# A change to a kernel

A Trainium2 kernel in raw Bass. Each change is traced through the code before it is run; then its result is given, and at the end why.

## The inputs

From the reference program:

~~~python
D_MODEL = 1024
BATCH = 1
SEQ = 1024
DEPTH = 2
EPS = 1e-6
Q_BLOCK = 128
HEAD_DIM = 64
MIX_WIDTH = D_MODEL
A_V = 2 * HEAD_DIM
A_WIDTH = MIX_WIDTH // 2
A_HEADS = A_WIDTH // A_V
B_WINDOWS = (2, 4, 8, 16)
B_GROUPS = len(B_WINDOWS)
B_WIDTH = MIX_WIDTH - A_WIDTH
B_GROUP_DIM = B_WIDTH // B_GROUPS
EVEN_IN = 2 * (2 * A_HEADS * HEAD_DIM) + A_WIDTH + B_WIDTH
C_WIDTH = MIX_WIDTH // 2
CONV_W = 3
D_WIDTH = MIX_WIDTH - C_WIDTH
D_HEADS = D_WIDTH // HEAD_DIM
D_BRANCHES = ((128, 1), (512, 4), (2048, 16))
ODD_IN = 3 * C_WIDTH + 3 * D_WIDTH
D_FF = -(-8 * D_MODEL // (3 * 256)) * 256
N_EVEN = (DEPTH + 1) // 2
N_ODD = DEPTH // 2
kernel_name = "hybrid_diffattn_pool_shortconv_dilated"
_drawn_inputs = setup_inputs
def setup_inputs(seed: int = 0) -> dict:
    key = jax.random.key(seed)
    ks = jax.random.split(key, 24)
    f32 = jnp.float32
    def nrm(k, shape, scale):
        return jax.random.normal(k, shape, f32) * scale
    return {
        "x": nrm(ks[0], (BATCH, SEQ, D_MODEL), 1.0),
        "norm_mix": 1.0 + nrm(ks[1], (DEPTH, D_MODEL), 0.05),
        "norm_ffn": 1.0 + nrm(ks[2], (DEPTH, D_MODEL), 0.05),
        "ev_w_in": nrm(ks[3], (N_EVEN, D_MODEL, EVEN_IN), D_MODEL ** -0.5),
        "ev_w_out": nrm(ks[4], (N_EVEN, MIX_WIDTH, D_MODEL), MIX_WIDTH ** -0.5),
        "ev_q_gain": 1.0 + nrm(ks[5], (N_EVEN, HEAD_DIM), 0.05),
        "ev_k_gain": 1.0 + nrm(ks[6], (N_EVEN, HEAD_DIM), 0.05),
        "ev_lambda_q1": nrm(ks[7], (N_EVEN, HEAD_DIM), 0.1),
        "ev_lambda_k1": nrm(ks[8], (N_EVEN, HEAD_DIM), 0.1),
        "ev_lambda_q2": nrm(ks[9], (N_EVEN, HEAD_DIM), 0.1),
        "ev_lambda_k2": nrm(ks[10], (N_EVEN, HEAD_DIM), 0.1),
        "ev_subln_gain": 1.0 + nrm(ks[11], (N_EVEN, A_V), 0.05),
        "ev_pool_w": nrm(ks[12], (N_EVEN, B_GROUPS, B_GROUP_DIM, B_GROUP_DIM), B_GROUP_DIM ** -0.5),
        "ev_pool_scale": 1.0 + nrm(ks[13], (N_EVEN, B_WIDTH), 0.1),
        "od_w_in": nrm(ks[14], (N_ODD, D_MODEL, ODD_IN), D_MODEL ** -0.5),
        "od_w_out": nrm(ks[15], (N_ODD, MIX_WIDTH, D_MODEL), MIX_WIDTH ** -0.5),
        "od_conv_w": nrm(ks[16], (N_ODD, CONV_W, C_WIDTH), CONV_W ** -0.5),
        "od_q_gain": 1.0 + nrm(ks[17], (N_ODD, HEAD_DIM), 0.05),
        "od_k_gain": 1.0 + nrm(ks[18], (N_ODD, HEAD_DIM), 0.05),
        "ffn_w_gate": nrm(ks[19], (DEPTH, D_MODEL, D_FF), D_MODEL ** -0.5),
        "ffn_w_up": nrm(ks[20], (DEPTH, D_MODEL, D_FF), D_MODEL ** -0.5),
        "ffn_w_down": nrm(ks[21], (DEPTH, D_FF, D_MODEL), D_FF ** -0.5),
    }
def setup_inputs(seed=0):
    import zlib
    import numpy as np
    out = dict(_drawn_inputs(seed))
    spreads = {}
    factors = {'ev_lambda_k1': 170.816,
     'ev_lambda_q2': 6.904,
     'ev_lambda_k2': 8.0,
     'od_q_gain': 8.0,
     'od_k_gain': 8.0,
     'ev_lambda_q1': 64.0}
    for name, (base, spread) in spreads.items():
        noise = np.random.default_rng([zlib.crc32(name.encode()), seed]).standard_normal(out[name].shape)
        drawn = base * np.exp(spread * noise) if base else spread * noise
        out[name] = __import__('jax').numpy.asarray(drawn.astype(out[name].dtype))
    for name, factor in factors.items():
        out[name] = (out[name] * factor).astype(out[name].dtype)
    return out
~~~

## The kernel

This version passes the check below. Parts that the changes do not touch are left out, as marked.

~~~python
from contextlib import ExitStack
import numpy as np
import concourse.bass as bass
from concourse import mybir
F32 = mybir.dt.float32
F32R = mybir.dt.float32r
BF16 = mybir.dt.bfloat16
ALU = mybir.AluOpType
ACT = mybir.ActivationFunctionType
AX_X = mybir.AxisListType.X
P = 128
TOK = 1024
D = 1024
NT = TOK // P
KC = D // P
HALF = 512
FF = 2816
FC = FF // P
FG = FC // 2
EPS = 1e-6
MASKED = -1.0e30
HD = 64
UNITS = 4
POOL_W = (2, 4, 8, 16)
BRANCHES = ((128, 1), (512, 4), (2048, 16))
LAMBDA_INIT = 0.2
# ... lines 27 to 43 left out
    def __init__(self, eng, sem):
        self.eng, self.sem, self.n, self.reg = eng, sem, 0, 0
    def did(self, ins):
        ins.then_inc(self.sem, 1)
        self.n += 1
    def wait(self):
        self.eng.wait_ge(self.sem, self.reg + self.n if not isinstance(self.reg, int) else self.n)
    def link(self, ins):
        self.did(ins)
        self.wait()
def trunk(nc, a, out):
    ctx = ExitStack()
    with ctx:
        base = (nc.sbuf_base + 31) // 32 * 32
        names = {}
        def at(name, shape, dt, offset):
            size = int(np.prod(shape[1:])) * (2 if dt == BF16 else 4)
            names[name] = (offset, size)
            return nc.alloc_sbuf_tensor_at(name, shape, dt, offset=base + offset)
        KB = 1024
# ... lines 64 to 67 left out
        X = at("X", [P, NT, D], F32, oX)
        HH = at("HH", [P, KC, TOK], F32R, oHH)
        HL = at("HL", [P, KC, TOK], F32R, oHL)
# ... lines 71 to 74 left out
        Y = at("Y", [P, NT, HALF], F32, oA)
# ... lines 76 to 79 left out
        OUT_W = ((WOh, WOl), (WDh, WDl))
        U = at("U", [P, 4, TOK], F32, oB)
        HIDh = at("HIDh", [P, 4, TOK], F32R, oC)
        HIDl = at("HIDl", [P, 4, TOK], F32R, oC + 16 * KB)
        WVh = [at("WVh0", [P, 4, HALF], F32R, oC + 8 * KB), at("WVh1", [P, 4, HALF], F32R, oB)]
        WVl = [at("WVl0", [P, 4, HALF], F32R, oC + 24 * KB), at("WVl1", [P, 4, HALF], F32R, oB + 8 * KB)]
        QK = at("QK", [P, 2 * UNITS, TOK], F32, oC)
        V = at("V", [P, NT, HALF], F32, oV)
        RG = at("RG", [P, 2, KC, P], F32, oRG)
        SQ = [at(f"SQ{b}", [P, HALF], F32, oRG + 2 * KB * b) for b in range(2)]
        QN = [at(f"QN{b}", [P, HALF], F32, oRG + 4 * KB + 2 * KB * b) for b in range(2)]
        QST = [at(f"QST{m}", [P, TOK], F32R, oRG + 4 * KB * m) for m in range(2)]
        RD = at("RD", [P, 2, D], F32, oRD)
        RV = at("RV", [P, 4, HALF], F32, oRD)
        RVB = at("RVB", [P, 4, HALF], F32, oRG)
        RVS = (RV, RVB)
        RQ = [at(f"RQ{b}", [P, 2, HALF], F32, oRD + 4 * KB * b) for b in range(2)]
        T0 = at("T0", [P, TOK], F32, oT)
        T1 = at("T1", [P, TOK], F32, oT + 4 * KB)
        DIST = at("DIST", [P, TOK], F32, oT)
        MASK = at("MASK", [P, TOK], F32, oT + 4 * KB)
        GB = at("GB", [P, D], F32, oK)
        JUNK = at("JUNK", [P, D], BF16, oK + 4 * KB)
        PW = at("PW", [P, 4, P], F32, oK + 4 * KB)
        IDN = at("IDN", [P, P], F32, oK + 6 * KB)
        so = [oK + 6 * KB + 512]
        def small(name, n):
            t = at(name, [P, n], F32, so[0])
            so[0] += (4 * n + 31) // 32 * 32
            return t
        K1 = [[at(f"K1{b}{m}", [P, TOK], F32R, oHH + 16 * KB * b + 4 * KB * m) for m in range(2)] for b in range(2)]
        K2 = [[at(f"K2{b}{m}", [P, TOK], F32R, oHH + 16 * KB * b + 8 * KB + 4 * KB * m) for m in range(2)] for b in range(2)]
        BIAS = [at(f"BIAS{m}", [P, TOK], F32, oHL + 4 * KB * m) for m in range(2)]
        PT = [at(f"PT{m}", [P, TOK], F32, oHL + 8 * KB + 4 * KB * m) for m in range(2)]
        PR = [[at(f"PR{m}{b}", [P, TOK], F32, oHL + 16 * KB + 8 * KB * m + 4 * KB * b) for b in range(2)] for m in range(2)]
        YJ = at("YJ", [P, P], F32, oHL + 12 * KB)
        SM = small("SM", 16 + 64)
        SSQ = small("SSQ", NT)
        MSQ = small("MSQ", NT)
        RST = small("RST", NT)
        QSS = small("QSS", 2 * 8)
        QMS = small("QMS", 2 * 8)
        QRS = small("QRS", 2 * 8)
        COLS = small("COLS", 21)
        GQ, CW, PSC, SUBG = COLS[:, 0:4], COLS[:, 4:16], COLS[:, 16:20], COLS[:, 20:21]
        EXPO = small("EXPO", 8)
        EPSP = small("EPSP", 8)
        NMX = small("NMX", 4)
        DEN = small("DEN", 4)
        RDN = small("RDN", 4)
        SCB = small("SCB", 2)
        YSS = small("YSS", 32)
        YRS = small("YRS", 32)
        LM = small("LM", 6)
        LV = at("LV", [P, 4, HD], F32, oV)
        LJ = at("LJ", [P, HD], F32, oV + 2 * KB)
        assert base + so[0] <= nc.sbuf_top, (base + so[0], nc.sbuf_top)
        PS = ctx.enter_context(nc.psum_tensor("PS", [P, 8 * HALF], F32))
        def bank(b, n=1):
            return PS[:, b * HALF:(b + n) * HALF]
        def sem(name):
            return ctx.enter_context(nc.semaphore(name))
        def sems(name, n=2):
            return [sem(f"{name}{i}") for i in range(n)]
        X_PARTS = ((0, 1), (1, 2), (2, 4), (4, 8))
        X_PART = [q for q, (t0, t1) in enumerate(X_PARTS) for _t in range(t0, t1)]
# ... lines 146 to 158 left out
        ht_done = sem("ht_done")
        wv_raw, wv_hi, wv_lo = sems("wv_raw"), sem("wv_hi"), sem("wv_lo")
        v_pe, v_out = sem("v_pe"), sem("v_out")
        ja_raw = [sems("ja_raw0"), sems("ja_raw1")]
# ... lines 163 to 199 left out
        V_COL = (1024, 2560)
        QK_COL = (0, 1536)
        JOBS = ([1536 + P * j for j in range(4)],
                [o + P * j for j in range(4) for o in (512, 1024, 0)])
        OUT_ORDER = ((2, 3, 0, 1), (0, 1, 2, 3))
        OUT_BANKS = 2 * NT
        STACK = [(K1, 0, 0, TOK), (K1, 1, 0, TOK)] + [(QST, m, c0, c1) for c0, c1 in ((0, 256), (256, TOK)) for m in range(2)]
        STACK0 = [(into, m, c0, c1) for into, c0, c1 in ((K1, 0, HALF), (QST, 0, HALF), (K1, HALF, TOK), (QST, HALF, TOK))
                  for m in range(2)]
        STACKS = len(STACK)
        LAYER_STACKS = len(STACK0) + UNITS * STACKS
        def stacks_before(L, u):
            return LAYER_STACKS * L + len(STACK0) - STACKS + STACKS * u
        def halves(m):
            rows = (slice(0, HD), slice(HD, P))
            return rows[m], rows[1 - m]
        def stack(step, b, u):
            into, m, c0, c1 = step
            own, other = halves(m)
            dst = into[b][m] if into is K1 else into[m]
            row = UNITS + u if into is K1 else u
            return QK[own, row, c0:c1], dst[own, c0:c1], dst[other, c0:c1]
        TURNS = [(m, i, c) for i in range(NT) for m in range(2) for c in range(i // 4 + 1)]
        def turn_bank(L, m, i, c):
            return bank(4 + c) if L == 0 else bank(4 + TURNS.index((m, i, c)) % 3)
        def weighed(L, m, i):
            return bank(6 + i % 2)[:, 0:P] if L == 0 else bank(7)[:, 0:HD]
        def norm_banks(n, t):
            b = 2 * (t % 2) + (4 if n % 2 == 1 and t >= NT - 2 else 0)
            return bank(b, 2)
        def last_ready(eng, n, t):
            if n == 0:
                eng.wait_ge(x_in[X_PART[t]], 16)
            elif n % 2 == 1:
                eng.wait_ge(od_add[n // 2], 4 + 3 * OUT_BANKS + 2 * t + 2)
            else:
                eng.wait_ge(fd_add[n // 2 - 1], 4 + (FG - 1) * OUT_BANKS + 2 * t + 2)
        block = ctx.enter_context(nc.Block())
        @block.sync
        def _(sp):
            def gain(n):
                sp.dma_start(GB[:], gains[n].broadcast_to([P, D])).then_inc(gain_in[n], 16)
            xv = a["x"][0].rearrange("(t p) d -> p t d", p=P)
            def load_x(q):
                t0, t1 = X_PARTS[q]
                sp.dma_start(X[:, t0:t1, :], xv[:, t0:t1, :]).then_inc(x_in[q], 16)
            load_x(0)
            load_x(1)
            gain(0)
            for L in range(2):
                wi = w_in[L][0].rearrange("(k p) n -> p k n", p=P)
                for h in range(2):
                    if L == 1:
                        if h == 0:
                            sp.wait_ge(wd_lo[0], FG)
                        else:
                            sp.wait_ge(w_lo[0], FC)
                    sp.dma_start(RVS[h][:], wi[:, 4 * h:4 * h + 4, V_COL[L]:V_COL[L] + HALF]).then_inc(wv_raw[h], 16)
                    if L == 0 and h == 0:
                        load_x(2)
                if L == 0:
                    load_x(3)
                    for j, nm in enumerate(("ev_lambda_q1", "ev_lambda_k1", "ev_lambda_q2", "ev_lambda_k2")):
                        sp.dma_start(LV[:, j, :], a[nm].broadcast_to([P, HD])).then_inc(lam_in, 16)
                sp.wait_ge(wv_lo, 2 * L + 2)
                for j, col in enumerate(JOBS[L]):
                    if j >= 2:
                        sp.wait_ge(ja_lo[L], j - 1)
                    elif L == 1:
                        sp.wait_ge(w_lo[0], FC)
                    sp.dma_start(RG[:, j % 2], wi[:, :, col:col + P]).then_inc(ja_raw[L][j % 2], 16)
                sp.wait_ge(wv_lo, 2 * L + 2)
                for s in range(2):
                    for q in range(4):
# ... lines 274 to 304 left out
                def load_gu(c):
                    sp.dma_start(RG[:, 0], wgv[:, :, bass.ds(c * P, P)]).then_inc(gu_raw[L], 16)
                    sp.dma_start(RG[:, 1], wuv[:, :, bass.ds(c * P, P)]).then_inc(gu_raw[L], 16)
                def load_gu_next(c):
                    sp.wait_ge(w_lo[L], c)
                    load_gu(c)
                def load_wd(g):
                    sp.wait_ge(wd_lo[L], g)
                    sp.dma_start(RD[:], wdv[bass.ds(g, 1)].rearrange("o p r n -> p (o r) n")).then_inc(wd_raw[L], 16)
# ... lines 314 to 340 left out
            sp.wait_ge(out_done, 16 * NT)
        @block.gpsimd
        def _(pool):
            nc.gpsimd.memset(IDN[:], 0.0).then_inc(idn_ok, 1)
            nc.gpsimd.memset(EXPO[:], -0.5).then_inc(idn_ok, 1)
            nc.gpsimd.memset(EPSP[:], P * EPS).then_inc(idn_ok, 1)
            pool.wait_ge(idn_ok, 3)
            nc.gpsimd.affine_select(out=IDN[:], in_=IDN[:], compare_op=ALU.not_equal, fill=1.0, base=0,
                                    pattern=[[-1, P]], channel_multiplier=1).then_inc(idn_ok, 1)
            def norm_power(n):
                for t in range(NT):
                    pool.wait_ge(ms_done, NT * n + t + 1)
                    nc.gpsimd.tensor_tensor(RST[:, t:t + 1], MSQ[:, t:t + 1], EXPO[:, 0:1], ALU.pow).then_inc(rs_done, 1)
            for L in range(2):
                norm_power(2 * L)
                with pool.Fori(0, NT) as i:
                    for b in range(2):
                        pool.wait_ge(qk_ms, 2 * NT * L + 2 * i + b + 1)
                        nc.gpsimd.tensor_tensor(QRS[:, 8 * b:8 * b + 8], QMS[:, 8 * b:8 * b + 8], EXPO[:, 0:8],
                                                ALU.pow).then_inc(qk_rs, 1)
                with pool.Fori(0, 2) as it:
                    for b in range(2):
                        for k in range(STACKS):
                            n = stacks_before(L, 2 * it + b + 1) + k
                            src, hi, lo = stack(STACK[k], 1 - b, 2 if b else 2 * it + 1)
                            pool.wait_ge(stack_hi, n + 1)
                            pool.wait_ge(stack_lo, n)
                            nc.gpsimd.tensor_tensor(lo, src, hi.bitcast(F32), ALU.subtract).then_inc(stack_lo, 1)
                        if L == 0:
                            g = 16 * it + 8 * b
                            sums = YSS[:, bass.ds(g, NT)]
                            pool.wait_ge(y_sq, g + NT)
                            pool.wait_ge(stack_lo, n + 1)
                            nc.gpsimd.tensor_tensor(sums, sums, EPSP[:], ALU.add).then_inc(y_ms, 1)
                            pool.wait_ge(y_ms, 2 * it + b + 1)
                            nc.gpsimd.tensor_tensor(YRS[:, bass.ds(g, NT)], sums, EXPO[:, 0:NT], ALU.pow).then_inc(y_rs, 1)
                            pool.wait_ge(y_rs, 2 * it + b + 1)
                norm_power(2 * L + 1)
        @block.tensor
        def _(pe):
            def mm3(dst, lh, ll, rh, rl, first, last):
                pe.matmul(dst, lh, rh, start=first, stop=False)
                pe.matmul(dst, lh, rl, start=False, stop=False)
                return pe.matmul(dst, ll, rh, start=False, stop=last)
            def columns(wh, wl, b0, halves=(0, 1), ks=range(KC)):
                for n in halves:
                    for k in ks:
                        ts = slice(HALF * n, HALF * n + HALF)
                        last = mm3(bank(b0 + n), wh[:, k, :], wl[:, k, :], HH[:, k, ts], HL[:, k, ts], k == 0, k == KC - 1)
                return last
            def norm_transpose(n, t):
                pe.wait_ge(hn_done, NT * n + t + 1)
                if n % 2 == 1 and t >= NT - 2:
                    pe.wait_ge(od_add[n // 2], 4 + 4 * OUT_BANKS)
                elif t >= 2:
                    pe.wait_ge(ht_done, NT * n + t - 1)
                src = (T0, T1)[t % 2]
                for k in range(KC):
                    last = pe.transpose(norm_banks(n, t)[:, P * k:P * k + P], src[:, P * k:P * k + P], IDN[:])
                last.then_inc(tp_done, 1)
            def value_tile(L, t):
                pe.wait_ge(ht_done, NT * (2 * L) + t + 1)
                if t >= 4:
                    pe.wait_ge(v_out, NT * L + t - 3)
                for k in range(KC):
                    if t == 0 and k % 4 == 0:
                        pe.wait_ge(wv_lo, 2 * L + k // 4 + 1)
                    wh, wl = WVh[k // 4][:, k % 4, :], WVl[k // 4][:, k % 4, :]
                    ts = slice(P * t, P * t + P)
                    last = mm3(bank(4 + t % 4), HH[:, k, ts], HL[:, k, ts], wh, wl, k == 0, k == KC - 1)
                last.then_inc(v_pe, 1)
            def down_tile(lh, ll, ck, wh, wl, t, n0, done, added):
                ts = slice(P * t, P * t + P)
                for n in range(2):
                    pe.wait_ge(added, n0 + 2 * t + n + 1)
                    cs = slice(HALF * n, HALF * n + HALF)
                    for r in range(2):
                        last = mm3(bank(4 + n + 2 * (t % 2)), lh[:, ck + r, ts], ll[:, ck + r, ts], wh[:, r, cs], wl[:, r, cs],
                                   r == 0, r == 1)
                    last.then_inc(done, 1)
            def score(L, m, b, g, i):
                pe.wait_ge(s_mx[m][L], g + i + 1)
                keys = P * (i + 1)
                for c0 in range(0, keys, HALF):
                    c1 = min(keys, c0 + HALF)
                    q, dst = QST[m][:, P * i:P * i + P], PS[:, 1024 * m + c0:1024 * m + c1]
                    pe.matmul(dst, q, K1[b][m][:, c0:c1], start=True, stop=False)
                    last = pe.matmul(dst, q, K2[b][m][:, c0:c1], start=False, stop=True)
                last.then_inc(s_pe[m][L], 1)
            def turn(L, m, g, h, i):
# ... lines 431 to 434 left out
                for c in range(i // 4 + 1):
                    if L == 1 and TURNS.index((m, i, c)) >= 3:
                        m0, i0, c0 = TURNS[TURNS.index((m, i, c)) - 3]
                        if c0 == 0:
                            pe.wait_ge(t_ea[m0][1], g + i0 + 1)
# ... lines 440 to 445 left out
            def weigh(L, m, u, g, h, i):
                pe.wait_ge(t_ea[m][L], g + i + 1)
                if L == 1 and i >= 4:
                    pe.wait_ge(t_ed[m][1], h + i - 3)
                if L == 0:
# ... lines 451 to 461 left out
                for f in (t_pe[0][L], t_pe[1][L], o_ok[0][L], o_ok[1][L]):
                    pe.sem_inc(f, 2)
                for f in (od_add[L], fd_add[L]):
                    pe.sem_inc(f, 4)
                pe.sem_inc(bank_free[L], NT)
            pe.wait_ge(idn_ok, 4)
            for L in range(2):
                if L == 0:
                    for t in range(NT + 2):
                        if t < NT:
                            norm_transpose(0, t)
                        if t >= 2:
                            value_tile(0, t - 2)
                else:
                    pe.wait_ge(hid_lo[0], FC)
                    pe.wait_ge(wd_lo[0], FG)
                    pe.wait_ge(mul_ok[0], FC)
                    for t in range(NT + 2):
                        if t < NT:
                            down_tile(HIDh, HIDl, 0, WOh, WOl, t, (FG - 1) * OUT_BANKS, fd_pe[0], fd_add[0])
                        if t == NT:
                            pe.wait_ge(fd_add[0], 4 + FG * OUT_BANKS)
                        if t >= NT:
                            value_tile(1, t - NT)
                        if t >= 2:
                            norm_transpose(2, t - 2)
                    for t in range(2, NT):
                        value_tile(1, t)
                pe.wait_ge(ht_done, NT * (2 * L) + NT)
                pe.wait_ge(v_out, NT * L + NT)
# ... lines 492 to 498 left out
                with pe.Fori(0, 2) as s:
                    def qk_turn(t):
                        pe.wait_ge(qk_n, 2 * NT * L + NT * s + t + 1)
                        for j in range(4):
                            last = pe.transpose(bank(t)[:, P * j:P * j + P], QN[t % 2][:, P * j:P * j + P], IDN[:])
                        last.then_inc(qk_tp, 1)
                    for q in range(4):
                        pe.wait_ge(wq_lo, 8 * L + 4 * s + q + 1)
                        for t in range(NT):
                            if q == 0:
                                pe.wait_ge(bank_free[L], NT * s + t + 1)
                                if t < 2 * pairs:
                                    pe.wait_ge(ja_free[L][t // 2], 1 + 2 * per // pairs)
                            ts = slice(P * t, P * t + P)
                            for r in range(2):
                                last = mm3(bank(t), HH[:, 2 * q + r, ts], HL[:, 2 * q + r, ts], WQh[q % 2][:, r, :], WQl[q % 2][:, r, :],
                                           q == 0 and r == 0, q == 3 and r == 1)
                            if q == 3:
                                last.then_inc(qk_pe, 1)
# ... lines 518 to 533 left out
                with pe.Fori(0, 2) as it:
                    for b in range(2):
# ... lines 536 to 544 left out
                        for i in range(NT):
                            if i == L:
                                pe.wait_ge(stack_lo, stacks + STACKS)
                            if i == 2 + L and b == 0:
                                pe.wait_ge(staged_rest, 64 * L + 64)
                            if L == 0:
# ... lines 551 to 587 left out
                for g in range(4):
# ... lines 589 to 597 left out
                    for t in range(NT):
                        down_tile(HH, HL, 2 * pair, *OUT_W[g % 2], t, g * OUT_BANKS, od_pe[L], od_add[L])
                        if g == 0 and t in ((1, 3, 5, 7), (3, 7))[L]:
                            turn_y(t // 2 if L == 0 else 2 + t // 4)
                        if g == 3 and t >= 2:
                            norm_transpose(n, t - 2)
                n = 2 * L + 1
                def gate_up(c, p):
                    pe.wait_ge(w_lo[L], c + 1)
                    columns(WGh[p][:, 0], WGl[p][:, 0], 0)
                    columns(WGh[p][:, 1], WGl[p][:, 1], 2).then_inc(gu_pe[L], 1)
                def down_half(grp, s, s_mod):
                    if s_mod % 2 == 0:
                        pe.wait_ge(hid_lo[L], 2 * grp + 2)
                        pe.wait_ge(wd_lo[L], grp + 1)
                    wh, wl = (WOh, WOl) if isinstance(grp, int) and grp == FG - 1 else (WDh, WDl)
                    for t in range(4 * (s_mod % 2), 4 * (s_mod % 2) + 4):
                        down_tile(HIDh, HIDl, 2 * (s_mod // 2 % 2), wh, wl, t, grp * OUT_BANKS, fd_pe[L], fd_add[L])
# ... lines 616 to 646 left out
        def _(act):
            act.dma_start(SM[:], a["small"]).then_inc(const_in, 16)
            act.dma_start(COLS[:], a["columns"]).then_inc(const_in, 16)
            def copy(dst, src, **kw):
                return nc.scalar.activation(dst, src, ACT.Copy, **kw)
            def norm_square(n, t):
                last_ready(act, n, t)
                if NT * n + t > 0:
                    act.wait_ge(sq_done, NT * n + t)
                nc.scalar.activation(JUNK[:], X[:, t, :], ACT.Square, accum_out=SSQ[:, t:t + 1]).then_inc(sq_done, 1)
            def norm_hi(n, t):
                act.wait_ge(tp_done, NT * n + t + 1)
                src = norm_banks(n, t).rearrange("p (k c) -> p k c", c=P)
                copy(HH[:, :, P * t:P * t + P], src).then_inc(hh_done, 1)
            def value_out(L, t):
                act.wait_ge(v_pe, NT * L + t + 1)
                copy(V[:, t, :], bank(4 + t % 4)).then_inc(v_out, 1)
            def split_v(L, h):
                act.wait_ge(wv_raw[h], 16 * (L + 1))
                if L == 1:
                    act.wait_ge(fd_pe[0], (FG - 1) * OUT_BANKS)
                copy(WVh[h][:], RVS[h][:]).then_inc(wv_hi, 1)
            def split_job(L, j):
                act.wait_ge(ja_raw[L][j % 2], 16 * (j // 2 + 1))
                if j >= 2:
                    act.wait_ge(ja_pe[L], j - 1)
                elif L == 1:
                    act.wait_ge(gu_pe[0], FC)
                copy(WGh[0][:, j % 2], RG[:, j % 2]).then_inc(ja_hi[L], 1)
            def split_qk(L, r):
                act.wait_ge(wq_raw[L][r % 2], 16 * (r // 2 + 1))
                if r < 2:
                    act.wait_ge(ja_pe[L], len(JOBS[L]) - 1 + r)
                elif (r - 2) % 4 == 3:
                    act.wait_ge(qk_pe, 2 * NT * L + NT * ((r - 2) // 4 + 1))
                else:
                    act.wait_ge(wq_pe[L], 3 * ((r - 2) // 4) + (r - 2) % 4 + 1)
                copy(WQh[r % 2][:], RQ[r % 2][:]).then_inc(wq_hi, 1)
            for L in range(2):
                n = 2 * L
                for t in range(NT + 3):
                    if t >= 3:
                        norm_hi(n, t - 3)
                    if t < NT:
                        norm_square(n, t)
                    if t in ((0, 1), (3, NT))[L]:
                        split_v(L, t // NT if L else t)
                    if L == 0 and t == 6:
                        act.wait_ge(lam_sum, 2)
                        nc.scalar.activation(LM[:, 2:4], LM[:, 0:2], ACT.Exp).then_inc(lam_exp, 1)
                    if t in ((4, 6), (NT + 1, NT + 2))[L]:
                        split_job(L, (t - 4) // 2 if L == 0 else t - NT - 1)
                    if L == 0 and t >= 6:
                        value_out(0, t - 6)
                for t in range(NT - 3 if L == 0 else 0, NT):
                    value_out(L, t)
                jobs = len(JOBS[L])
                for j in range(jobs):
                    if j == jobs - 1:
                        split_qk(L, 0)
                    act.wait_ge(ja_pe[L], j + 1)
                    if L == 0:
                        if j > 0:
                            act.wait_ge(uc_done, j)
# ... lines 711 to 718 left out
                def qk_out(s, t):
                    act.wait_ge(qk_tp, 2 * NT * L + NT * s + t + 1)
                    dst = QK[:, 4 * s:4 * s + 4, P * t:P * t + P]
                    c = 2 * L + s
                    copy(dst, bank(t).rearrange("p (j c) -> p j c", c=P), scale=GQ[:, c:c + 1]).then_inc(bank_free[L], 1)
                def stack_high(step, b, u):
                    src, hi, _lo = stack(step, b, u)
                    copy(hi, src).then_inc(stack_hi, 1)
                act.wait_ge(consts_ok, 3)
                for s in range(2):
# ... lines 729 to 739 left out
                    for t in range(NT - 5, NT):
                        qk_out(s, t)
                        if s == 1 and t in (4, 5):
                            act.wait_ge(bank_free[L], 8 + NT + 4)
                            stack_high(STACK0[t - 4], 0, 0)
# ... lines 745 to 755 left out
                        def expo(m, i):
                            act.wait_ge(s_mx[m][L], g + i + 2)
                            c = m + 2 * (i % 2)
                            pr = PR[m][i % 2][:, 0:P * (i + 1)]
                            nc.scalar.activation(pr, pr, ACT.Exp, bias=NMX[:, c:c + 1], scale=-1.0,
                                                 accum_out=DEN[:, c:c + 1]).then_inc(s_ex[m][L], 1)
                        def turned(m, i):
                            act.wait_ge(t_pe[m][L], g + i + 3)
                            w = P * (i + 1) if L == 0 else min(HALF, P * (i + 1))
                            src = PS[:, 4 * HALF:4 * HALF + w] if L == 0 else turn_bank(1, m, i, 0)[:, 0:w]
                            copy(PT[m][:, 0:w], src).then_inc(t_ea[m][L], 1)
                        def scaled(i):
                            act.wait_ge(o_pe[0][0], g + i + 1)
                            c = 2 * (i % 2)
                            act.wait_ge(o_ok[0][0], g + i + 2)
                            nc.scalar.activation(YJ[:], weighed(0, 0, i), ACT.Square, scale=RDN[:, c:c + 1],
                                                 accum_out=YSS[:, bass.ds(g + i, 1)]).then_inc(y_sq, 1)
                            copy(Y[:, i, bass.ds((2 * it + b) * P, P)], weighed(0, 0, i), scale=RDN[:, c:c + 1]).then_inc(o_ok[0][0], 1)
# ... lines 774 to 805 left out
                def y_hi(j):
                    act.wait_ge(yt_pe, 4 * L + j + 1)
                    kw = dict(scale=SUBG[:, 0:1]) if L == 0 else {}
                    copy(HH[:, (0, 4)[L] + j, :], PS[:, 1024 * (j % 2):1024 * (j % 2) + 1024], **kw).then_inc(yt_hi, 1)
                def split_o(g):
                    act.wait_ge(wo_raw[L], 16 * (g + 1))
                    if g == 0:
                        for m in range(L + 1):
                            act.wait_ge(o_pe[m][L], 8 * UNITS)
                    elif g == 1:
                        act.wait_ge(uh_lo[L], 4)
                    else:
                        act.wait_ge(od_pe[L], (g - 1) * OUT_BANKS)
                    copy(OUT_W[g % 2][0][:], RD[:]).then_inc(wo_hi, 1)
                def u_hi(c):
                    copy(HH[:, (4, 0)[L] + c, :], U[:, c, :]).then_inc(uh_hi[L], 1)
# ... lines 822 to 842 left out
                def split_gu(c, p):
                    act.wait_ge(gu_raw[L], 32 * c + 32)
                    if isinstance(c, int) and c == 0:
                        act.wait_ge(yt_pe, 4 * L + 4)
                    elif isinstance(c, int) and c == 1:
                        act.wait_ge(od_pe[L], 3 * OUT_BANKS)
                    else:
                        act.wait_ge(gu_pe[L], c - 1)
                    copy(WGh[p][:], RG[:]).then_inc(w_hi[L], 1)
                def split_d(g):
                    act.wait_ge(wd_raw[L], 16 * g + 16)
                    last = isinstance(g, int) and g == FG - 1
                    if last:
                        act.wait_ge(gu_pe[L], FC)
                    elif isinstance(g, int) and g == 0:
                        act.wait_ge(od_pe[L], 4 * OUT_BANKS)
                    else:
                        act.wait_ge(fd_pe[L], g * OUT_BANKS)
                    copy((WOh if last else WDh)[:], RD[:]).then_inc(wd_hi[L], 1)
                def silu(c):
                    act.wait_ge(gu_pe[L], c + 1)
                    b = 4 if isinstance(c, int) and c == 1 else 0
                    if b:
                        act.wait_ge(mul_ok[L], 1)
                    nc.scalar.activation(T0[:], bank(b, 2), ACT.Silu).then_inc(silu_ok[L], 1)
                def hidden_hi(c, slot):
                    act.wait_ge(mul_ok[L], c + 1)
                    copy(HIDh[:, slot, :], T1[:]).then_inc(hid_hi[L], 1)
                split_gu(0, 0)
                for t in range(NT + 3):
                    if t >= 3:
                        norm_hi(n, t - 3)
                    if t < NT:
                        norm_square(n, t)
# ... lines 877 to 883 left out
                def half_step(s, c, group, more):
                    silu(c)
                    hidden_hi(c, (s + 2) % 4)
                    if more:
                        split_gu(c + 2, s % 2)
                    if s % 2 == 1:
                        split_d(group)
# ... lines 891 to 896 left out
        def _(dve):
            seq = Tally(dve, dve_seq)
            v = nc.vector
            def low(dst, src, hi):
                return v.tensor_tensor(dst, src, hi.bitcast(F32), ALU.subtract)
            dve.wait_ge(const_in, 32)
            v.tensor_scalar(GQ[:, 0:1], GQ[:, 0:1], HD ** -0.5, None, ALU.mult).then_inc(consts_ok, 1)
            v.tensor_scalar(GQ[:, 2:3], GQ[:, 2:3], HD ** -0.5, None, ALU.mult).then_inc(consts_ok, 1)
            v.tensor_scalar(SUBG, SUBG, (1.0 - LAMBDA_INIT) * P ** 0.5, None, ALU.mult).then_inc(consts_ok, 1)
            def lambda_sums():
                dve.wait_ge(lam_in, 64)
                for j in range(2):
                    v.tensor_tensor_reduce(out=LJ[:], in0=LV[:, 2 * j, :], in1=LV[:, 2 * j + 1, :], scale=1.0, scalar=0.0,
                                           op0=ALU.mult, op1=ALU.add, accum_out=LM[:, j:j + 1]).then_inc(lam_sum, 1)
                    dve.wait_ge(lam_sum, j + 1)
            def norm_mean(n, t):
                dve.wait_ge(sq_done, NT * n + t + 1)
                v.tensor_scalar(MSQ[:, t:t + 1], SSQ[:, t:t + 1], 1.0 / D, EPS, ALU.mult, ALU.add).then_inc(ms_done, 1)
            def norm_apply(n, t):
                dve.wait_ge(rs_done, NT * n + t + 1)
                if t == 0:
                    dve.wait_ge(gain_in[n], 16)
                if t >= 2:
                    dve.wait_ge(tp_done, NT * n + t - 1)
                last_ready(dve, n, t)
                v.scalar_tensor_tensor(out=(T0, T1)[t % 2][:], in0=X[:, t, :], scalar=RST[:, t:t + 1], in1=GB[:],
                                       op0=ALU.mult, op1=ALU.mult).then_inc(hn_done, 1)
            def norm_lo(n, t):
                dve.wait_ge(hh_done, NT * n + t + 1)
                cols = slice(P * t, P * t + P)
                src = norm_banks(n, t).rearrange("p (k c) -> p k c", c=P)
                low(HL[:, :, cols], src, HH[:, :, cols]).then_inc(ht_done, 1)
            def split_v(L, h):
                dve.wait_ge(wv_hi, 2 * L + h + 1)
                low(WVl[h][:], RVS[h][:], WVh[h][:]).then_inc(wv_lo, 1)
            def split_job(L, j):
                dve.wait_ge(ja_hi[L], j + 1)
                low(WGl[0][:, j % 2], RG[:, j % 2], WGh[0][:, j % 2]).then_inc(ja_lo[L], 1)
            def split_qk(L, r):
                dve.wait_ge(wq_hi, 8 * L + r + 1)
                low(WQl[r % 2][:], RQ[r % 2][:], WQh[r % 2][:]).then_inc(wq_lo, 1)
            def add(done, added, n, t, h):
                dve.wait_ge(done, n + 1)
                xs = X[:, t, HALF * h:HALF * h + HALF]
                v.tensor_tensor(xs, bank(4 + h + 2 * (t % 2)), xs, ALU.add).then_inc(added, 1)
            for L in range(2):
                n = 2 * L
                for t in range(NT + 3):
                    if t >= 3:
                        norm_lo(n, t - 3)
                    if L == 1 and t < NT:
                        if t == 0:
                            dve.wait_ge(fd_add[0], 4 + (FG - 1) * OUT_BANKS)
                        for h in range(2):
                            add(fd_pe[0], fd_add[0], (FG - 1) * OUT_BANKS + 2 * t + h, t, h)
                    if 1 <= t <= NT:
                        norm_apply(n, t - 1)
                    if t < NT:
                        norm_mean(n, t)
                    if t in ((1, 2), (3, NT))[L]:
                        split_v(L, t // NT if L else t - 1)
                    if t == 5 and L == 0:
                        lambda_sums()
                    if t in ((4, 6), (NT + 1, NT + 2))[L]:
                        split_job(L, (t - 4) // 2 if L == 0 else t - NT - 1)
                if L == 0:
                    dve.wait_ge(lam_exp, 1)
                    seq.link(v.tensor_tensor(LM[:, 4:5], LM[:, 2:3], LM[:, 3:4], ALU.subtract))
                    seq.link(v.tensor_scalar(LM[:, 5:6], LM[:, 4:5], -1.0, -LAMBDA_INIT, ALU.mult, ALU.add))
                if L == 0:
                    for c, w in enumerate(POOL_W):
# ... lines 968 to 974 left out
                        while sh < w:
                            dst = T1[:] if src is not T1 and sh in (1, 4) else U[:, c, :]
                            seq.did(v.tensor_copy(dst[:, 0:sh], src[:, 0:sh]))
                            seq.link(v.tensor_tensor(dst[:, sh:TOK], src[:, sh:TOK], src[:, 0:TOK - sh], ALU.add))
                            src, sh = dst, 2 * sh
                        seq.link(v.tensor_tensor(src[:, 0:16], src[:, 0:16], SM[:, 16 + 16 * c:32 + 16 * c], ALU.mult))
                        v.scalar_tensor_tensor(out=U[:, c, :], in0=src, scalar=1.0 / w, in1=T0[:],
                                               op0=ALU.mult, op1=ALU.subtract).then_inc(uc_done, 1)
                else:
                    for c in range(4):
# ... lines 985 to 1003 left out
                def qk_stats(s, t):
                    b = t % 2
                    dve.wait_ge(qk_sq, 2 * NT * L + NT * s + t + 1)
                    seq.link(v.tensor_reduce(QSS[:, 8 * b:8 * b + 8], SQ[b][:].rearrange("p (g d) -> p g d", d=HD), AX_X, ALU.add))
                    v.tensor_scalar(QMS[:, 8 * b:8 * b + 8], QSS[:, 8 * b:8 * b + 8], 1.0 / HD, EPS, ALU.mult,
                                    ALU.add).then_inc(qk_ms, 1)
# ... lines 1010 to 1034 left out
                def bias(m, b, hd):
                    att.did(v.scalar_tensor_tensor(out=BIAS[m if L else b][:], in0=DIST[:], scalar=SM[:, bass.ds(hd + 8 * L, 1)],
                                                   in1=MASK[:], op0=ALU.mult, op1=ALU.add))
# ... lines 1038 to 1040 left out
                for k, step in enumerate(STACK0):
                    src, hi, lo = stack(step, 0, 0)
                    if k == 4 and L == 1:
                        bias(1, 0, 1)
                    dve.wait_ge(stack_hi, LAYER_STACKS * L + k + 1)
                    if k > 0:
                        dve.wait_ge(stack_lo, LAYER_STACKS * L + k)
                    v.tensor_tensor(lo, src, hi.bitcast(F32), ALU.subtract).then_inc(stack_lo, 1)
                if L == 0:
                    for c in (1, 3):
# ... lines 1051 to 1054 left out
                with dve.Fori(0, 2) as it:
                    att.reg = per_iter * it
                    for b in range(2):
                        u = 2 * it + b
                        g, h4 = 16 * it + 8 * b, 8 * it + 4 * b
                        def biased(m, i):
                            dve.wait_ge(s_pe[m][L], g + i + 1)
                            dve.wait_ge(t_pe[m][L], g + i + 1) if m <= L else None
                            dve.sem_inc(waited, 1)
                            keys, c = P * (i + 1), m + 2 * (i % 2)
                            table = BIAS[m if L else b][:, P * (7 - i):TOK]
                            v.tensor_tensor_reduce(out=PR[m][i % 2][:, 0:keys], in0=PS[:, 1024 * m:1024 * m + keys], in1=table,
                                                   scale=-1.0, scalar=3.0e38, op0=ALU.add, op1=ALU.min,
                                                   accum_out=NMX[:, c:c + 1]).then_inc(s_mx[m][L], 1)
                        def turned(m, i):
                            if i >= 4:
                                dve.wait_ge(t_pe[m][L], g + i + 3)
                                w = P * (i + 1)
                                v.tensor_copy(PT[m][:, HALF:w], turn_bank(1, m, i, 1)[:, 0:w - HALF]).then_inc(t_ed[m][1], 1)
                        def combine(i):
                            c0 = 2 * (i % 2)
                            dve.wait_ge(s_ex[0][0], g + i + 1)
                            dve.wait_ge(s_ex[1][0], g + i + 1)
                            dve.wait_ge(o_ok[0][0], g + i + 1)
                            att.link(v.reciprocal(RDN[:, c0:c0 + 2], DEN[:, c0:c0 + 2]))
                            att.link(v.tensor_scalar(SCB[:, i % 2:i % 2 + 1], RDN[:, c0 + 1:c0 + 2], DEN[:, c0:c0 + 1], LM[:, 5:6],
                                                     ALU.mult, ALU.mult))
                            ks = slice(0, P * (i + 1))
                            v.scalar_tensor_tensor(out=PR[0][i % 2][:, ks], in0=PR[1][i % 2][:, ks], scalar=SCB[:, i % 2:i % 2 + 1],
                                                   in1=PR[0][i % 2][:, ks], op0=ALU.mult, op1=ALU.add).then_inc(c_ok, 1)
                        def scaled(m, i):
                            c = m + 2 * (i % 2)
                            dve.wait_ge(s_ex[m][1], g + i + 1)
                            att.link(v.reciprocal(RDN[:, c:c + 1], DEN[:, c:c + 1]))
                            dve.wait_ge(o_pe[m][1], g + i + 1)
                            v.tensor_scalar(Y[:, i, bass.ds(u * P + HD * m, HD)], weighed(1, m, i), RDN[:, c:c + 1], None,
                                            ALU.mult).then_inc(o_ok[m][1], 1)
                        def next_bias(m):
                            if L == 0:
                                dve.wait_ge(s_mx[1][0], g + 1)
                            else:
                                dve.wait_ge(s_mx[m][1], g + 9)
                            bias(m, 1 - b, u + 1 if L == 0 else 2 * u + 2 + m)
# ... lines 1098 to 1125 left out
                def y_lo(j):
                    dve.wait_ge(yt_hi, 4 * L + j + 1)
                    src, c = PS[:, 1024 * (j % 2):1024 * (j % 2) + 1024], (0, 4)[L] + j
                    if L == 0:
                        v.scalar_tensor_tensor(out=HL[:, c, :], in0=src, scalar=SUBG[:, 0:1], in1=HH[:, c, :].bitcast(F32),
                                               op0=ALU.mult, op1=ALU.subtract).then_inc(yt_lo, 1)
                    else:
                        low(HL[:, c, :], src, HH[:, c, :]).then_inc(yt_lo, 1)
                def split_o(g):
                    dve.wait_ge(wo_hi, 4 * L + g + 1)
                    low(OUT_W[g % 2][1][:], RD[:], OUT_W[g % 2][0][:]).then_inc(wo_lo, 1)
                n = 2 * L + 1
                def u_lo(c):
                    at_c = (4, 0)[L] + c
                    dve.wait_ge(uh_hi[L], c + 1)
                    low(HL[:, at_c, :], U[:, c, :], HH[:, at_c, :]).then_inc(uh_lo[L], 1)
                def add_tiles(t0, t1):
                    for t in range(t0, t1):
                        for h in range(2):
                            add(od_pe[L], od_add[L], 2 * t + h, t, h)
# ... lines 1146 to 1189 left out
                def split_gu(c, p):
                    dve.wait_ge(w_hi[L], c + 1)
                    low(WGl[p][:], RG[:], WGh[p][:]).then_inc(w_lo[L], 1)
                def split_d(g):
                    dve.wait_ge(wd_hi[L], g + 1)
                    wh, wl = (WOh, WOl) if isinstance(g, int) and g == FG - 1 else (WDh, WDl)
                    low(wl[:], RD[:], wh[:]).then_inc(wd_lo[L], 1)
                def product(c):
                    dve.wait_ge(silu_ok[L], c + 1)
                    if not isinstance(c, int) or c > 0:
                        dve.wait_ge(hid_lo[L], c)
                    b = 6 if isinstance(c, int) and c == 1 else 2
                    v.tensor_tensor(T1[:], bank(b, 2), T0[:], ALU.mult).then_inc(mul_ok[L], 1)
                def hidden_lo(c, slot):
                    dve.wait_ge(hid_hi[L], c + 1)
                    low(HIDl[:, slot, :], T1[:], HIDh[:, slot, :]).then_inc(hid_lo[L], 1)
# ... lines 1206 to 1248 left out
_INS = ["x", "norm_mix", "norm_ffn", "ev_w_in", "ev_w_out", "ev_lambda_q1", "ev_lambda_k1",
        "ev_lambda_q2", "ev_lambda_k2", "ev_pool_w", "od_w_in", "od_w_out",
        "ffn_w_gate", "ffn_w_up", "ffn_w_down"]
def columns_of(inputs):
    gains = [np.tile(np.asarray(inputs[n])[0], 2)[:, None] for n in ("ev_q_gain", "ev_k_gain", "od_q_gain", "od_k_gain")]
    taps = np.asarray(inputs["od_conv_w"])[0].reshape(12, P).T
    scale = np.asarray(inputs["ev_pool_scale"])[0].reshape(4, P).T
    return np.ascontiguousarray(np.concatenate(gains + [taps, scale, np.asarray(inputs["ev_subln_gain"]).T], axis=1))
def kernel(**inputs):
# ... lines 1258 to 1264 left out
    aps = {n[3:]: nc.dram_tensor(n, x.shape, mybir.dt.from_np(x.dtype), kind="ExternalInput").ap() for n, x in arrays.items()}
    out = nc.dram_tensor("out_x", (1, TOK, D), F32, kind="ExternalOutput").ap()
# ... lines 1267 to 1270 left out
~~~

## The check

Each version is built for the chip and then run in the instruction-level simulator with its race detector on. The run must end, and the outputs must be finite and agree with the reference within bounds. A version can fail by a data race, a semaphore race, a deadlock, NaN or inf, wrong values, a read of memory that it has not written, or a refusal by the build. The simulator fills memory that was never written with NaN and refuses most reads of bytes that still belong to an earlier tile.

## Change 1, to the kernel above

~~~diff
--- before.py
+++ after.py
@@ -219,6 +219,7 @@
             dst = into[b][m] if into is K1 else into[m]
             row = UNITS + u if into is K1 else u
             return QK[own, row, c0:c1], dst[own, c0:c1], dst[other, c0:c1]
+        WV_LO = ((1, 2), (4, 6))
         TURNS = [(m, i, c) for i in range(NT) for m in range(2) for c in range(i // 4 + 1)]
         def turn_bank(L, m, i, c):
             return bank(4 + c) if L == 0 else bank(4 + TURNS.index((m, i, c)) % 3)
@@ -255,13 +256,12 @@
                         else:
                             sp.wait_ge(w_lo[0], FC)
                     sp.dma_start(RVS[h][:], wi[:, 4 * h:4 * h + 4, V_COL[L]:V_COL[L] + HALF]).then_inc(wv_raw[h], 16)
-                    if L == 0 and h == 0:
-                        load_x(2)
-                if L == 0:
+                if L == 0:
+                    load_x(2)
                     load_x(3)
                     for j, nm in enumerate(("ev_lambda_q1", "ev_lambda_k1", "ev_lambda_q2", "ev_lambda_k2")):
                         sp.dma_start(LV[:, j, :], a[nm].broadcast_to([P, HD])).then_inc(lam_in, 16)
-                sp.wait_ge(wv_lo, 2 * L + 2)
+                sp.wait_ge(wv_lo, WV_LO[L][1])
                 for j, col in enumerate(JOBS[L]):
                     if j >= 2:
                         sp.wait_ge(ja_lo[L], j - 1)
@@ -351,6 +351,12 @@
                 for t in range(NT):
                     pool.wait_ge(ms_done, NT * n + t + 1)
                     nc.gpsimd.tensor_tensor(RST[:, t:t + 1], MSQ[:, t:t + 1], EXPO[:, 0:1], ALU.pow).then_inc(rs_done, 1)
+                    if n == 2 and t in (1, 2, 4, 5):
+                        q = (1, 2, 4, 5).index(t)
+                        h, ks = q // 2, slice(2 * (q % 2), 2 * (q % 2) + 2)
+                        pool.wait_ge(wv_hi, 2 + h + 1)
+                        nc.gpsimd.tensor_tensor(WVl[h][:, ks, :], RVS[h][:, ks, :], WVh[h][:, ks, :].bitcast(F32),
+                                                ALU.subtract).then_inc(wv_lo, 1)
             for L in range(2):
                 norm_power(2 * L)
                 with pool.Fori(0, NT) as i:
@@ -404,7 +410,7 @@
                     pe.wait_ge(v_out, NT * L + t - 3)
                 for k in range(KC):
                     if t == 0 and k % 4 == 0:
-                        pe.wait_ge(wv_lo, 2 * L + k // 4 + 1)
+                        pe.wait_ge(wv_lo, WV_LO[L][k // 4])
                     wh, wl = WVh[k // 4][:, k % 4, :], WVl[k // 4][:, k % 4, :]
                     ts = slice(P * t, P * t + P)
                     last = mm3(bank(4 + t % 4), HH[:, k, ts], HL[:, k, ts], wh, wl, k == 0, k == KC - 1)
@@ -468,10 +474,10 @@
             for L in range(2):
                 if L == 0:
                     for t in range(NT + 2):
+                        if t >= 2:
+                            value_tile(0, t - 2)
                         if t < NT:
                             norm_transpose(0, t)
-                        if t >= 2:
-                            value_tile(0, t - 2)
                 else:
                     pe.wait_ge(hid_lo[0], FC)
                     pe.wait_ge(wd_lo[0], FG)
@@ -684,13 +690,17 @@
                 copy(WQh[r % 2][:], RQ[r % 2][:]).then_inc(wq_hi, 1)
             for L in range(2):
                 n = 2 * L
-                for t in range(NT + 3):
-                    if t >= 3:
-                        norm_hi(n, t - 3)
+                lag = 2 + L
+                for t in range(NT + lag):
+                    if t >= lag:
+                        norm_hi(n, t - lag)
+                    if L == 0 and t == 2:
+                        split_v(0, 0)
+                        split_v(0, 1)
                     if t < NT:
                         norm_square(n, t)
-                    if t in ((0, 1), (3, NT))[L]:
-                        split_v(L, t // NT if L else t)
+                    if L == 1 and t in (1, 4):
+                        split_v(1, t // 4)
                     if L == 0 and t == 6:
                         act.wait_ge(lam_sum, 2)
                         nc.scalar.activation(LM[:, 2:4], LM[:, 0:2], ACT.Exp).then_inc(lam_exp, 1)
@@ -926,8 +936,8 @@
                 cols = slice(P * t, P * t + P)
                 src = norm_banks(n, t).rearrange("p (k c) -> p k c", c=P)
                 low(HL[:, :, cols], src, HH[:, :, cols]).then_inc(ht_done, 1)
-            def split_v(L, h):
-                dve.wait_ge(wv_hi, 2 * L + h + 1)
+            def split_v(h):
+                dve.wait_ge(wv_hi, h + 1)
                 low(WVl[h][:], RVS[h][:], WVh[h][:]).then_inc(wv_lo, 1)
             def split_job(L, j):
                 dve.wait_ge(ja_hi[L], j + 1)
@@ -942,7 +952,7 @@
             for L in range(2):
                 n = 2 * L
                 for t in range(NT + 3):
-                    if t >= 3:
+                    if L == 1 and t >= 3:
                         norm_lo(n, t - 3)
                     if L == 1 and t < NT:
                         if t == 0:
@@ -951,10 +961,13 @@
                             add(fd_pe[0], fd_add[0], (FG - 1) * OUT_BANKS + 2 * t + h, t, h)
                     if 1 <= t <= NT:
                         norm_apply(n, t - 1)
+                    if L == 0 and 2 <= t < NT + 2:
+                        norm_lo(0, t - 2)
+                    if L == 0 and t == 2:
+                        split_v(0)
+                        split_v(1)
                     if t < NT:
                         norm_mean(n, t)
-                    if t in ((1, 2), (3, NT))[L]:
-                        split_v(L, t // NT if L else t - 1)
                     if t == 5 and L == 0:
                         lambda_sums()
                     if t in ((4, 6), (NT + 1, NT + 2))[L]:
~~~

### Trace

1. Hunks in order.
- `WV_LO = ((1, 2), (4, 6))`: a table of thresholds for `wv_lo`.
- SP: `load_x(2)` moves behind both `RVS` loads, and the wait before the job loads becomes `WV_LO[L][1]` (2, then 6).
- Pool `norm_power`: for n == 2, four subtracts write `WVl[h][:, ks, :]`, each adding 1 to `wv_lo`.
- PE `value_tile`: the thresholds come from `WV_LO`.
- PE, layer 0: `value_tile(0, t - 2)` now precedes `norm_transpose(0, t)`.
- ACT: `lag = 2 + L`; the loop has `NT + lag` trips; both layer-0 `split_v` calls sit at t == 2, the layer-1 ones at t = 1 and 4.
- DVE: `split_v(h)` serves layer 0 only, at t == 2; `norm_lo(0, t - 2)` follows `norm_apply` in layer 0.

2. Do the `wv_lo` counts agree? In layer 0 DVE adds 2. In layer 1 Pool adds at t = 1, 2 (h = 0) and 4, 5 (h = 1), taking the count to 3, 4, 5, 6. PE waits for 1 and 2, then 4 and 6, which match the halves. The later SP line `sp.wait_ge(wv_lo, 2 * L + 2)` asks for only 4 in layer 1, but SP has already passed 6 on the same queue. Could a Pool increment meet a layer-0 wait? Pool first waits `wv_hi` at 3, which needs ACT's layer-1 split, which needs `wv_raw[0]` at 32, and SP issues that load only after `wv_lo` reached 2. No.

3. Are the Pool operands legal? `WVl`, `RVS` and `WVh` are all SBUF, so the Trainium skill's rule that GpSimd cannot access PSUM is not touched. The slices are two rows of 512 in each operand, on 128 partitions. `pool.wait_ge(wv_hi, 2 + h + 1)` orders the read of `WVh` and, through ACT's own `wv_raw` wait, the read of `RVS`.

4. Does splitting earlier in layer 1 overwrite live data? `WVh0` at oC + 8 KB covers slots 2 and 3 of `HIDh`, and `WVl0` at oC + 24 KB the same slots of `HIDl`. The last group (10) is read from slot 0 by `down_tile(HIDh, HIDl, 0, WOh, WOl, ...)`; group 9 used slots 2 and 3. ACT's `act.wait_ge(fd_pe[0], (FG - 1) * OUT_BANKS)` is 160, the end of group 9. For half 1 at oB, the addresses of `WD` and `WO` are in the omitted lines. `split_o` waits `uh_lo[L]` at 4, the end of `U`, before group 1 writes `WDh`, which suggests that `WD` is what shares oB; its last use is also group 9. That part stays an inference.

5. Layer 0 start-up: can the new PE order lock?
- ACT t = 2 runs `norm_hi(0, 0)`, which needs `tp_done` 1, from PE trip 0.
- DVE t = 2 applies tile 1, then `norm_lo(0, 0)` needs `hh_done` 1, and its splits need `wv_hi` 1 and 2, all from ACT t = 2, which asks nothing of DVE beyond tile 0's apply.
- PE trip 2 runs `value_tile(0, 0)` with `ht_done` 1 and `wv_lo` 1 and 2, then transposes tile 2 with `hn_done` 3, from DVE t = 3. DVE t = 3 needs `sq_done` 4, from ACT t = 3, and `hh_done` 2, from PE trip 1.
The pipeline starts.

6. Middle trip: PE trip 6 runs `value_tile(0, 4)` and waits `v_out` at 1. ACT t = 6 gives `norm_hi(0, 4)` (transposed in PE trip 4), the `lam_sum` wait (DVE t = 5), `split_job(0, 1)` and `value_out(0, 0)`. So `v_out` becomes 1. DVE t = 6 needs `hh_done` 5, already produced at the head of ACT t = 6. The trip moves on.

7. Last trips: how many `value_out(0, ...)` calls remain with a lag of 2? The line is `if L == 0 and t >= 6: value_out(0, t - 6)`. With `range(NT + lag)` = `range(10)`, t = 6, 7, 8, 9 gives tiles 0, 1, 2, 3. The earlier `range(NT + 3)` also had t = 10, which gave tile 4. The tail after the loop, untouched by the diff, is `for t in range(NT - 3 if L == 0 else 0, NT)`: tiles 5, 6, 7. Tile 4 is copied by neither loop.

8. What counts on that copy? Each call adds 1 to `v_out`, so layer 0 ends at 4 + 3 = 7. Inside `value_tile` the largest threshold is t - 3 = 4 at t = 7, met by ACT t = 9, so all eight value tiles run and `v_pe` reaches 8; the tail's waits for 6, 7, 8 pass. PE then executes `pe.wait_ge(ht_done, NT * (2 * L) + NT)`, 8, which DVE t = 9 supplies, and `pe.wait_ge(v_out, NT * L + NT)`, which asks for 8. The count is 7.

9. Can anything else raise `v_out`? Its only printed increment is in `value_out`. The layer-1 calls come after ACT has left layer 0. After the tail, ACT enters the jobs: j = 0 reaches `act.wait_ge(ja_pe[L], j + 1)`. The job matmuls follow PE's `v_out` wait, in the partly omitted stretch, and PE's layer-0 statements before it are only transposes and value tiles. PE therefore waits for ACT's eighth copy while ACT waits for PE's first job. DVE, Pool and SP then run dry behind them.

10. Could a race come first, in layer 0? `norm_transpose(0, t)` reuses banks 0-1 or 2-3 after `ht_done` t - 1, which follows both ACT's and DVE's reads of tile t - 2. Value banks 4-7 are reused after `v_out` t - 3; the first four copies are tiles 0 to 3 in order, so the count still names the right bank. `LV` shares oV with `V`, and ACT waits `lam_sum` 2 before the first `value_out`. The later `load_x(2)` is covered by `last_ready` on ACT and DVE.

11. Forecast. The missing `value_out(0, 4)` is certain on every schedule and is met at the end of the layer-0 value tiles. It would also leave `V[:, 4, :]` unwritten, but PE's wait for 8 against 7 stops the run before any use. The layer-1 aliasing of step 4 is never reached. A deadlock is expected.

Verdict before the run: it deadlocks (chance of passing: 2 in 100).

### Result

The version deadlocked.

~~~text
DeadlockException: Deadlock detected!
simulate(): machine quiescent with 19 timeline(s) still parked — deadlock:
  core 0 I-1191: parked on SemWait { wait: SyncWait { sync_type: semaphore, id: 126, ant_name: Some("v_out"), wait_mode: sem_ge_imm, wait_value: Some(8), wait_reg: None }, receive_overhead_ns: 12 }
  core 0 I-155: parked on SemWait { wait: SyncWait { sync_type: semaphore, id: 148, ant_name: Some("wq_lo"), wait_mode: sem_ge_imm, wait_value: Some(1), wait_reg: None }, receive_overhead_ns: 0 }
  core 0 I-530: parked on SemWait { wait: SyncWait { sync_type: semaphore, id: 153, ant_name: Some("qk_ms"), wait_mode: sem_ge_reg, wait_value: None, wait_reg: Some("Pool_tmp_527") }, receive_overhead_ns: 35 }
  core 0 I-8398: parked on SemWait { wait: SyncWait { sync_type: semaphore, id: 135, ant_name: Some("ja_pe0"), wait_mode: sem_ge_imm, wait_value: Some(1), wait_reg: None }, receive_overhead_ns: 8 }
  core 0 I-9899: parked on SemWait { wait: SyncWait { sync_type: semaphore, id: 131, ant_name: Some("ja_hi0"), wait_mode: sem_ge_imm, wait_value: Some(3), wait_reg: None }, receive_overhead_ns: 7 }
[cut]
~~~

## Trying a fix

Steps 7 and 8 found this: the parked `v_out` wait for 8 is PE's at the end of the layer-0 value tiles, where seven copies exist, and `ja_pe0` at 1 is ACT's first job wait. The tail must start at tile 4, after its last `v_pe` prerequisites. The message is cut.

~~~diff
--- before.py
+++ after.py
@@ -709,5 +709,5 @@
                     if L == 0 and t >= 6:
                         value_out(0, t - 6)
-                for t in range(NT - 3 if L == 0 else 0, NT):
+                for t in range(NT - 4 if L == 0 else 0, NT):
                     value_out(L, t)
                 jobs = len(JOBS[L])
~~~

The loop copies tiles 0 to 3 and the tail 4 to 7, so `v_out` reaches 8 in order and `V[:, 4, :]` is written. PE's last value tile needs only 4 copies, so the later tail adds no cycle. The risk is layer 1, not reached before: the earlier splits wait for `fd_pe[0]` at 160, which frees slots 2 and 3, but for half 1 the placement of `WDh` at oB is only likely. Chance of passing: 88 in 100.

The patched version passed the check.

The run confirms that eight copies close the deadlock, and that layer 1's earlier splits pass in the simulator; the patched version was not run on a chip. It cures the fault, adds no wait beyond the `v_pe` wait inside the restored `value_out(0, 4)`, and gives up no part of the change. "The tail must start at tile 4" is too strong: a loop trip t = 10 for `value_out` would also do. That `WDh` lies at oB was a guess at left-out lines.

## Why change 1 failed

A wait for at least a count needs increments that add up to that count, and each value tile brings one by its own copy. The rule comes from the code and the message. Before the change, `range(NT + 3)` had a trip t = 10 that copied tile 4 and so protected the same tail line. A chip would be expected to hang too; the Trainium skill's page "Debugging Trainium Hangs" names unsatisfiable semaphore waits as a usual cause.

The trace in hindsight. The trace's forecast was right, and steps 7 and 8 decided it. One slip: step 5 says "`hh_done` 2, from PE trip 1", but `norm_hi` on ACT makes that increment, at t = 3; PE trip 1 supplies `tp_done` 2. The pipeline argument survives. Step 4's placing of `WD` at oB and step 9's placing of the job matmuls rested on left-out lines. The patched version keeps the Pool splits and the earlier layer-1 splits, and it passed in the simulator, which agrees with steps 2 to 4.

To carry over. When a pipelined loop's lag or its trip count is changed, list the indices handled by every stage in that loop and by its drain loop, and compare the total with the semaphore count that the consumer waits for.
